# A change to a kernel

A Trainium2 kernel in raw Bass for eight cores. Each change is traced through the code before it is run; then its result is given, and at the end why.

## The inputs

From the reference program:

~~~python
D_MODEL = 1024
BATCH = 1
SEQ = 512
DEPTH = 1
MLA_HEADS = 8
MLA_NOPE = 64
MLA_ROPE = 32
MLA_V = 64
MLA_Q_RANK = 384
MLA_KV_RANK = 256
RET_HEADS = 4
RET_DK = 64
RET_DV = 128
RET_CHUNK = 128
FF_DIM = 2816
Q_BLOCK = 128
ROPE_BASE = 10000.0
NORM_EPS = 1e-6
GN_EPS = 1e-6
IN_SIZES = (MLA_Q_RANK, MLA_KV_RANK, MLA_ROPE,
            RET_HEADS * RET_DK, RET_HEADS * RET_DK, RET_HEADS * RET_DV, RET_HEADS * RET_DV,
            D_MODEL, D_MODEL)
IN_WIDTH = sum(IN_SIZES)
kernel_name = "hybrid_mla_retention_gated_macaron"
_drawn_inputs = setup_inputs
def setup_inputs(seed: int = 0) -> dict:
    key = jax.random.key(seed)
    ks = jax.random.split(key, 24)
    f32 = jnp.float32
    def w(k, shape, fan_in):
        return jax.random.normal(k, (DEPTH,) + shape, f32) * (fan_in ** -0.5)
    def gain(k, n):
        return 1.0 + 0.02 * jax.random.normal(k, (DEPTH, n), f32)
    return {
        "x": jax.random.normal(ks[0], (BATCH, SEQ, D_MODEL), f32),
        "positions": jnp.broadcast_to(jnp.arange(SEQ, dtype=jnp.int32), (BATCH, SEQ)),
        "ffn1_pre_w": gain(ks[1], D_MODEL),
        "ffn1_w1": w(ks[2], (D_MODEL, 2 * FF_DIM), D_MODEL),
        "ffn1_w2": w(ks[3], (FF_DIM, D_MODEL), FF_DIM),
        "ffn1_post_w": gain(ks[4], D_MODEL),
        "mix_pre_w": gain(ks[5], D_MODEL),
        "w_in": w(ks[6], (D_MODEL, IN_WIDTH), D_MODEL),
        "mla_q_norm_w": gain(ks[7], MLA_Q_RANK),
        "mla_w_uq": w(ks[8], (MLA_Q_RANK, MLA_HEADS * (MLA_NOPE + MLA_ROPE)), MLA_Q_RANK),
        "mla_kv_norm_w": gain(ks[9], MLA_KV_RANK),
        "mla_w_ukv": w(ks[10], (MLA_KV_RANK, MLA_HEADS * (MLA_NOPE + MLA_V)), MLA_KV_RANK),
        "ret_gn_w": gain(ks[11], RET_HEADS * RET_DV),
        "w_branch_mla": w(ks[12], (MLA_HEADS * MLA_V, D_MODEL), MLA_HEADS * MLA_V),
        "w_branch_ret": w(ks[13], (RET_HEADS * RET_DV, D_MODEL), RET_HEADS * RET_DV),
        "w_out": w(ks[14], (D_MODEL, D_MODEL), D_MODEL),
        "mix_post_w": gain(ks[15], D_MODEL),
        "ffn2_pre_w": gain(ks[16], D_MODEL),
        "ffn2_w1": w(ks[17], (D_MODEL, 2 * FF_DIM), D_MODEL),
        "ffn2_w2": w(ks[18], (FF_DIM, D_MODEL), FF_DIM),
        "ffn2_post_w": gain(ks[19], D_MODEL),
    }
def setup_inputs(seed=0):
    import zlib
    import numpy as np
    out = dict(_drawn_inputs(seed))
    spreads = {}
    factors = {'ffn1_post_w': 3.93,
     'mla_q_norm_w': 8.0,
     'mla_kv_norm_w': 8.0,
     'ret_gn_w': 32.568,
     'mix_post_w': 11.041,
     'ffn2_pre_w': 19.289,
     'ffn2_post_w': 34.744}
    for name, (base, spread) in spreads.items():
        noise = np.random.default_rng([zlib.crc32(name.encode()), seed]).standard_normal(out[name].shape)
        drawn = base * np.exp(spread * noise) if base else spread * noise
        out[name] = __import__('jax').numpy.asarray(drawn.astype(out[name].dtype))
    for name, factor in factors.items():
        out[name] = (out[name] * factor).astype(out[name].dtype)
    return out
~~~

## The kernel

This version passes the check below. Parts that the changes do not touch are left out, as marked.

~~~python
import math
import concourse.bass as bass
from concourse import mybir
F32 = mybir.dt.float32
F32R = mybir.dt.float32r
I32 = mybir.dt.int32
ACT = mybir.ActivationFunctionType
ALU = mybir.AluOpType
AX = mybir.AxisListType
CORES = 8
P = 128
D = 1024
KD = D // P
T = 512
TB = T // P
OWN = T // CORES
FF = 2816
NJ = FF // P
PART = [8, 7, 7]
PART0 = [0, 8, 15]
QR, KVR = 384, 256
NQ, NKV = QR // P, KVR // P
HEADS, NOPE, ROPE, DV = 8, 64, 32, 64
DQK = NOPE + ROPE
# ... lines 25 to 27 left out
MASKED = -1e30
HALF = D // 2
HP = HEADS // 2
# ... lines 31 to 37 stand in the diff
UF1 = 0
# ... lines 39 to 44 stand in the diff
                 ("uq", NQ, HEADS * P, 2), ("br", 4, D, 2), ("bm", 4, D, 2), ("wo", KD, D, 2)]
                + [(f"w1_{i}", KD, 4 * w, 1) for i, w in enumerate(W1_COLS)] + [("w2", NJ, D, 2)])
OWN_UNITS = [(name, k0, min(step, rows - k0), width) for name, rows, width, step in OWN_PRODUCTS
# ... lines 48 to 58 left out
SLOT_OF = [INPUT_SLOTS[n - OWN_UNIT0["uq"]] if u[0] == "uq" else
# ... lines 60 to 62 left out
PRE1, POST1, PREM, CKV = 0, 1, 3, 5
SPLIT = {POST1: 1}
CHUNKS = [KD, KD, 1, KD, KD, NKV]
FIRST_HALF = (POST1, PREM)
SQ0 = [sum(CHUNKS[:n]) for n in range(len(CHUNKS) + 1)]
# ... lines 68 to 70 left out
for _name, _n in (("pre1", KD), ("post1", KD), ("prem", KD), ("qn", NQ), ("kvn", NKV), ("gn", RH),
                  ("pre2", KD), ("eps", 1), ("eps4", 1), ("freq_m", 1), ("sign_m", 1),
                  ("freq_r", 1), ("sign_r", 1), ("half_pi", 1)):
    COLS[_name] = _at
    _at += _n
NCOLS = _at
# ... lines 77 to 89 left out
READ = {name: sum(r for _, b, r in PRODUCTS[:i + 1] if b == bank) for i, (name, bank, _) in enumerate(PRODUCTS)}
# ... lines 91 to 99 left out
def pi_parts(n):
    rest, out = 2 * math.pi, []
    for i in range(n):
        step = 2.0 ** (-9 - 12 * i)
        part = math.floor(rest / step) * step if i < n - 1 else rest
# ... lines 105 to 111 stand in the diff
    def place(name, shape, dt):
        size = (math.prod(shape[1:]) * 4 + 31) // 32 * 32
        top[0] += size
        return at(name, shape, dt, top[0] - size)
# ... lines 116 to 123 stand in the diff
    xl = place("xl", [P, KD, T], F32R)
    fo = at("fo", [P, KD, T], F32, xh_at)
    sq = [place(f"sq{s}", [P, T], F32) for s in range(2)]
    av = [place(f"av{s}", [P, T], F32) for s in range(2)]
    acc_at = top[0]
    acc = place("acc", [P, T], F32)
    rsb = place("rsb", [P, T], F32)
# ... lines 131 to 133 left out
    ones, ident, pair = cst[:, 0:P], cst[:, P:2 * P], cst[:, 2 * P:3 * P]
# ... lines 135 to 139 left out
    (rown, rhalf, qss, qrms, qrec, cqfac, mrms, mrec, hrms, hrec, fss, frms, frec) = [
        place(n, [P, 1], F32) for n in ("rown rhalf qss qrms qrec cqfac mrms mrec hrms hrec fss frms frec").split()]
# ... lines 142 to 149 stand in the diff
    turns_hi = at("turns_hi", [P, T], F32, u + 110592)
# ... lines 151 to 199 left out
    psum = nc.alloc_psum_tensor("psum", [P, 8, T], F32)
    COL, BC, SECOND = 6, 7, 3
    def g(name, i=0, rows=slice(0, P)):
        return gain[rows, COLS[name] + i:COLS[name] + i + 1]
    def gains(name, n):
        return gain[:, COLS[name]:COLS[name] + n]
    sems = ("blank_ready first0 first1 first_hi first_lo raw0 raw1 raw2 raw3 cols_landed cst_landed hi_ready "
            "lo_ready unit_used x0 x1 x2 x3 x4 x5 x6 x7 xh_ready xl_ready sq_ready acc_ready col_ready "
            "rms_ready rc_ready dg_ready bc_ready rsb_ready rscol_ready gs_ready silu_ready sgr_ready a_ready "
            "ah_ready al_ready f_copied fs_ready h_ready pos_landed preloaded half_done chain act_chain "
# ... lines 210 to 216 stand in the diff
        e.matmul(dst, lhs_hi, rhs_hi, start=start, stop=False, skip_group_check=True)
        e.matmul(dst, lhs_hi, rhs_lo, start=False, stop=False, skip_group_check=True)
        return e.matmul(dst, lhs_lo, rhs_hi, start=False, stop=stop, skip_group_check=True)
    def bank_free(e, name):
        before = READ[name] - READERS[name]
        if before:
            e.wait_ge(S[f"bank{BANK[name]}_read"], before)
    def made(e, name):
        e.wait_ge(S["made"], MADE[name])
    def frees(ins, name):
        ins.then_inc(S[f"bank{BANK[name]}_read"], 1)
    def was_read(e, name):
        e.wait_ge(S[f"bank{BANK[name]}_read"], READ[name])
    def of(name, rows=slice(0, P), cols=slice(0, T)):
        return psum[rows, BANK[name], cols]
    A, B = slice(0, OWN), slice(OWN, P)
# ... lines 233 to 239 stand in the diff
        cols = slice(UNIT // 2 * half, UNIT // 2 * (half + 1))
        e.dma_start(raw[n0][:, cols], src[:, cols]).then_inc(S[f"raw{n0}" if half else f"first{n0}"], 16)
    def split_hi_half(e, n0, half):
        cols = slice(UNIT // 2 * half, UNIT // 2 * (half + 1))
        e.wait_ge(S[f"raw{n0}" if half else f"first{n0}"], 16)
        e.activation(whi[n0][:, cols], raw[n0][:, cols], ACT.Copy).then_inc(S["hi_ready" if half else "first_hi"], 1)
    def split_lo_half(e, n0, half):
        cols = slice(UNIT // 2 * half, UNIT // 2 * (half + 1))
# ... lines 248 to 264 stand in the diff
        return whi[n0 % RING][:, P * k:P * k + P], wlo[n0 % RING][:, P * k:P * k + P]
# ... lines 266 to 272 left out
    def square(e, n, i, src, cols=slice(0, T)):
        slots = 4 if n in BY_HALVES else 2
        if i >= slots:
            e.wait_ge(S["acc_ready"], AC0[n] + i - slots + 1)
        elif n:
            e.wait_ge(S["col_ready"], n - 1 if n == PREM + 1 else n)
        if i == 2 and n == PREM:
            e.wait_ge(S["al_ready"], NJ)
        e.activation(square_at(n, i)[:, cols], src, ACT.Square).then_inc(S["sq_ready"], 1)
    def accumulate(e, n, i):
        if i == CHUNKS[n] - 1 and n in AS_IT_IS:
            return
        e.wait_ge(S["sq_ready"], SQ0[n] + i + 1)
        t = slice(0, T) if n == POST1 and i < KD - SPLIT[n] else tokens_of(n)
        src = square_at(n, i)[:, t]
        if i == 0 and n - 1 != POST1:
            if n:
                e.wait_ge(S["col_ready"], n - 1 if n == PREM + 1 else n)
            e.tensor_copy(acc[:, t], src).then_inc(S["acc_ready"], 1)
        else:
            e.wait_ge(S["acc_ready"], AC0[n] + i)
            e.tensor_tensor(acc[:, t], acc[:, t], src, ALU.add).then_inc(S["acc_ready"], 1)
# ... lines 295 to 330 left out
        elif n in (POST1, PREM + 1, CKV):
# ... lines 332 to 342 left out
    def keep_rs(e, n):
# ... lines 344 to 347 left out
        e.activation(rsb[:, t], psum[:, BC, t], ACT.Copy).then_inc(S["rsb_ready"], 1)
    PRE = ("pre1", "prem")
    def entered(s, half, k):
        return k + 1 if s == 0 else KD + KD * half + k + 1
    def enter_act(e, s, k, half=0):
        t = HALVES[half] if s else slice(0, T)
        if s == 0:
            if k == 0:
                e.wait_ge(S["cols_landed"], 16)
# ... lines 357 to 375 stand in the diff
    WARM_START = 28
    block = nc.Block()
    with block as block:
        @block.sync
        def _(sp):
            load_half(sp, wf1[0], 0, 0)
            sp.dma_start(gain[:], cols).then_inc(S["cols_landed"], 16)
            for k in range(KD):
                sp.dma_start(hres[:, k, :], x[:, k, :]).then_inc(S[f"x{k}"], 16)
# ... lines 385 to 389 left out
            load(sp, wf1[2], 2)
# ... lines 391 to 398 stand in the diff
                name, _, rows_in, width = OWN_UNITS[n]
                slot = SLOT_OF[n]
                if TURN_OF[n] > 1:
                    done, value = RELEASE[max(m for m in range(n) if SLOT_OF[m] == slot)]
                    sp.wait_ge(S[done], value)
                elif slot < EARLY_SLOTS:
                    sp.wait_ge(S["unit_used"], UM - 2 + (slot >= 2) + (slot >= 3))
                elif slot in INPUT_SLOTS:
                    sp.wait_ge(S["unit_used"], UNIT_OF["rv1"] + 1)
# ... lines 408 to 438 left out
        def _(pe):
            def first_units(s, n0, banks):
                for half in range(2 if s else 1):
                    t = HALVES[half] if s else slice(0, T)
                    lags = [LAG if s and half == 0 and c == 2 else 0 for c in range(len(banks))]
                    for step in range(KD + max(lags)):
                        if step < KD:
                            pe.wait_ge(S["xl_ready"], entered(s, half, step))
                        for c, dst in enumerate(banks):
# ... lines 448 to 451 left out
                                pe.wait_ge(S["first_lo"], n0 + c + 1)
# ... lines 453 to 459 stand in the diff
                            sum_columns(pe, (POST1 + 1, PREM)[half])
                        if s and step == CAST_AT[half]:
                            broadcast(pe, (POST1 + 1, PREM)[half])
            def unit8(n0, dst, ks=range(KD)):
                if ks[0] == 0:
# ... lines 465 to 471 stand in the diff
            for _ in range(WARM_START):
# ... lines 473 to 477 left out
            sum_columns(pe, PRE1)
# ... lines 479 to 501 stand in the diff
            for half in range(2):
                t = HALVES[half]
                pe.wait_ge(S["sq_ready"], SQ0[POST1] + KD - 2 + half)
                for j, (n, k, last) in enumerate(tiles_of):
                    if k == 0:
                        pe.wait_ge(S["lo_ready"], n + 1)
                    hi, lo = tile(n, k)
# ... lines 509 to 763 left out
        def _(act):
# ... lines 765 to 776 left out
            preload(act, ACT.Sqrt)
# ... lines 778 to 799 stand in the diff
            last_out(act, 0)
# ... lines 801 to 926 left out
            def gate(i):
                made(act, f"g{i}")
                act.wait_ge(S["h2_factor"], 1)
                if i >= 2:
                    was_read(act, f"u{i - 2}")
                w = slice(0, W1_COLS[i])
                frees(act.activation(silu2[:, i % 2, w], of(f"g{i}", cols=w), ACT.Silu, scale=hrec[:]), f"g{i}")
# ... lines 934 to 949 left out
        def _(dve):
# ... lines 951 to 955 left out
            def rotation_angle(t):
                if t == 0:
                    dve.wait_ge(S["pos_landed"], 16)
                    for i, name in enumerate(("freq_m", "freq_r")):
                        link(dve.tensor_scalar(angle[:, i, :], posi[:], g(name), None, ALU.mult))
                a = angle[:, t, :]
                magic = 1.5 * 2.0 ** 23
                link(dve.tensor_scalar(turns[:], a, 1 / (2 * math.pi), magic, ALU.mult, ALU.add))
                link(dve.tensor_scalar(turns[:], turns[:], magic, None, ALU.subtract))
                link(dve.tensor_scalar(turns_hi[:], turns[:], 1 / 4096.0, magic, ALU.mult, ALU.add))
                link(dve.tensor_scalar(turns_hi[:], turns_hi[:], magic, None, ALU.subtract))
                link(dve.scalar_tensor_tensor(out=turns[:], in0=turns_hi[:], scalar=-4096.0, in1=turns[:],
                                              op0=ALU.mult, op1=ALU.add))
                for part in pi_parts(4):
                    for src, f in ((turns_hi, 4096.0), (turns, 1.0)):
                        link(dve.scalar_tensor_tensor(out=a, in0=src[:], scalar=-part * f, in1=a,
                                                      op0=ALU.mult, op1=ALU.add))
                link(dve.tensor_scalar(a, a, 3.1415925, -3.1415925, ALU.min, ALU.max))
# ... lines 974 to 981 left out
            for k in range(KD):
                accumulate(dve, PRE1, k)
                if k in SPLIT_AT:
# ... lines 985 to 1011 stand in the diff
                t = HALVES[half]
                for k in range(KD + 2):
                    if k < KD:
                        if k == 0:
                            dve.wait_ge(S["bc_ready"], POST1 + half + 1)
                        dve.tensor_tensor(fo[:, k, t], fo[:, k, t], psum[:, (BC, SECOND)[half], t],
                                          ALU.mult).then_inc(S["fs_ready"], 1)
# ... lines 1019 to 1024 stand in the diff
                        accumulate(dve, POST1 + 1, 0)
# ... lines 1026 to 1171 left out
                dve.tensor_tensor(mg[:, part], tm[:, part], tr[:, part], ALU.add).then_inc(S["merged"], 1)
# ... lines 1173 to 1215 left out
            dve.wait_ge(S["h2_ready"], 2)
            for i in range(2):
                part = slice(QUARTER * i, QUARTER * (i + 1))
                dve.scalar_tensor_tensor(out=fin[:, part], in0=mp[:, part], scalar=frec[:], in1=h2[:, part],
                                         op0=ALU.mult, op1=ALU.add).then_inc(S["fin_ready"], 1)
        @block.gpsimd
# ... lines 1222 to 1233 stand in the diff
                accumulate(pool, PREM + k // KD, k % KD)
                if k == KD - 1:
                    pool.wait_ge(S["lo_ready"], UM + 3)
                    split_lo(pool, UM + 3)
            pool.wait_ge(S["h_ready"], 2 * KD)
            pool.tensor_copy(hown[:].rearrange("p c h t -> p h c t"),
                             hres[:, :, 0:OWN].rearrange("p (h c) t -> p h c t", h=2)).then_inc(S["ho_ready"], 1)
# ... lines 1241 to 1249 left out
def kernel(**inputs):
# ... lines 1251 to 1254 left out
    def tiles(m, col_lists):
        t = m.reshape(-1, P, m.shape[1])
# ... lines 1257 to 1270 stand in the diff
    paired = [h for c in range(HP) for h in (c, c + HP)]
    def kv_unit(name):
        kind, i = name.rstrip("0123456789"), int(name[len(name.rstrip("0123456789")):] or 0)
        if kind in ("ckv", "rk"):
# ... lines 1275 to 1285 left out
    w1, w2 = w["ffn2_w1"][0], w["ffn2_w2"][0]
# ... lines 1287 to 1299 left out
    cols = np.zeros((P, NCOLS), np.float32)
# ... lines 1301 to 1305 left out
    for name, v in (("eps", EPS), ("eps4", 4 * EPS), ("half_pi", math.pi / 2),
# ... lines 1307 to 1309 left out
                    ("sign_r", np.where(p % 64 < 32, 1.0, -1.0))):
# ... lines 1311 to 1317 stand in the diff
    for core in range(CORES):
# ... lines 1319 to 1321 left out
        mask = np.tile(np.where(lag >= 0, 0.0, MASKED), (2, 1))
        lag = lag.T.reshape(TB, P, OWN).transpose(1, 0, 2)
        decay = np.stack([np.where(lag >= 0, np.exp(np.maximum(lag, 0) * np.log(1 - 2.0 ** (-5.0 - h))), 0.0)
                          for h in range(RH)], axis=1) * RDK ** -0.5
        in_maps.append({
            "x_t": np.ascontiguousarray(w["x"][0][order].T.reshape(KD, P, T).transpose(1, 0, 2)),
            "pos_b": np.ascontiguousarray(np.broadcast_to(w["positions"][0][order][None, :], (P, T))),
# ... lines 1329 to 1335 stand in the diff
    return np.concatenate([np.concatenate([r.results[c]["out_tok"][:OWN], r.results[c]["out_tok"][OWN:]], axis=1)
                           for c in range(CORES)])[None]
~~~

## The check

Each version is built for the chip and then run in the instruction-level simulator with its race detector on. The run must end, and the outputs must be finite and agree with the reference within bounds. A version can fail by a data race, a semaphore race, a deadlock, NaN or inf, wrong values, a read of memory that it has not written, or a refusal by the build. The simulator fills memory that was never written with NaN and refuses most reads of bytes that still belong to an earlier tile. The race detector takes semaphore waits and drains, with what follows from them, as order. Queue order serves between TensorE's matmuls and transposes, except in the row-tile case below; on another engine it does not order a compute instruction's write after an earlier compute instruction's read, whatever the distance. It also counts as data races, when nothing orders them, two engines on one PSUM bank and 32-partition quadrant, reads included; two matmuls from different row tiles of one tiling mode into one bank and quadrant; and two Pool instructions in which different Q7 cores both read or both write the same 16 partitions, the cores being counted from each operand's start partition. A wait on an engine's compute instruction covers its earlier compute instructions. Most reads of SBUF or PSUM bytes last written under another tensor's name are refused, padding included.

## Change 1, to the kernel above

~~~diff
--- before.py
+++ after.py
@@ -31,7 +31,8 @@
 QUARTER = HALF // 2
 BY_COLUMN = [half * HP + c for c in range(HP) for half in range(2)]
 UNIT = KD * P
-W1_UNITS, W2_UNITS = 2 * NJ, len(PART) * KD
+PLAIN = 6
+W1_UNITS, W2_UNITS = 2 * PLAIN, len(PART) * KD
 RING = 4
 HALVES = [slice(0, T // 2), slice(T // 2, T)]
 KV_UNITS = ["ckv0", "ckv1", "kr", "rk0", "rk1", "rv0", "rv1", "rv2", "rv3", "kn", "v"]
@@ -39,6 +40,22 @@
 UM = UF1 + W1_UNITS + W2_UNITS
 U_END = UM + len(KV_UNITS)
 UNIT_OF = {name: UM + i for i, name in enumerate(KV_UNITS)}
+FAST = range(PLAIN, NJ)
+STEPS = [("p1", PLAIN), ("p5", PLAIN)]
+for _j in FAST:
+    _next = [_j + 1] if _j + 1 < NJ else []
+    STEPS += [("p6", _j), ("p2", _j), *(("p1", _n) for _n in _next), ("p7", _j), ("p3", _j),
+              *(("p5", _n) for _n in _next), ("p4", _j)]
+STEP = {name: i for i, name in enumerate(STEPS)}
+LEFT = {"p1": "a11", "p2": "a12", "p3": "s4", "p4": "a22", "p5": "s1", "p6": "s2", "p7": "s3"}
+RIGHT = {"p1": "b11", "p2": "b21", "p3": "b22", "p4": "t4", "p5": "t1", "p6": "t2", "p7": "t3"}
+MOVING = ["b11", "t1", "b21", "b22", "t2", "t3", "t4"]
+SUMS = [name for name in STEPS if LEFT[name[0]][0] == "s"]
+SUM_AT_STEP = {name: i for i, name in enumerate(SUMS)}
+WSLOTS, STAGES, LEAD = 12, 4, 9
+KH = KD // 2
+BLOCK = KH * P
+TH = T // 2
 W1_COLS = [512, 512, 384]
 W1_COL0 = [0, 512, 1024]
 OWN_PRODUCTS = ([("cqrq", KD, QR + RH * RDK, 2), ("rg", KD, RH * RDV, 4), ("gm", KD, D, 2), ("gr", KD, D, 2),
@@ -105,7 +122,7 @@
         out.append(part)
         rest -= part
     return out
-def build(nc, x, pos, wf1, wkv, wown, cols, consts, rows, mask, decay, out):
+def build(nc, x, pos, wf1, wfast, wkv, wown, cols, consts, rows, mask, decay, out):
     top = [-(-nc.sbuf_base // 128) * 128]
     def at(name, shape, dt, offset):
         return nc.alloc_sbuf_tensor_at(name, shape, dt, offset=offset)
@@ -116,8 +133,10 @@
     raw_at = top[0]
     whi_at = raw_at + 4 * UNIT * RING
     lies = [(U_END - 1 - n) % RING for n in range(RING)]
+    def lies_at(i, s):
+        return raw_at + 4 * UNIT * (RING * i + lies[s])
     place("ring", [P, 3 * RING, UNIT], F32)
-    raw, whi, wlo = ([at(f"{n}{s}", [P, UNIT], dt, raw_at + 4 * UNIT * (RING * i + lies[s])) for s in range(RING)]
+    raw, whi, wlo = ([at(f"{n}{s}", [P, UNIT], dt, lies_at(i, s)) for s in range(RING)]
                      for i, (n, dt) in enumerate((("raw", F32), ("whi", F32R), ("wlo", F32R))))
     xh_at = top[0]
     xh = place("xh", [P, KD, T], F32R)
@@ -142,8 +161,23 @@
     (mx, nmx, lsum, linv) = [place(n, [P, HP], F32) for n in ("mx", "nmx", "lsum", "linv")]
     (ysum, yss, yrms, yrec, mss, hss) = [place(n, [P, 2], F32) for n in ("ysum", "yss", "yrms", "yrec", "mss", "hss")]
     u = -(-top[0] // 64) * 64
-    ah = at("ah", [P, NJ, T], F32R, u)
-    al = at("al", [P, NJ, T], F32R, u + 45056)
+    act1 = at("act1", [P, NJ, T], F32, u)
+    al = at("al", [P, NJ, T], F32R, u)
+    ah = at("ah", [P, NJ, T], F32R, u + 45056)
+    xh0 = at("xh0", [P, KD, T], F32R, u + 12288)
+    xl0 = at("xl0", [P, KD, T], F32R, u + 28672)
+    moving_at = ([(xh_at + 4096 * i, xh_at + 16384 + 4096 * i) for i in range(4)]
+                 + [(u + 65536 + 8192 * i, u + 69632 + 8192 * i) for i in range(3)])
+    xch, xcl, xcf = ({name: at(f"{n}_{name}", [P, KH, TH], dt, a[part]) for name, a in zip(MOVING, moving_at)}
+                     for n, part, dt in (("xch", 0, F32R), ("xcl", 1, F32R), ("xcf", 1, F32)))
+    stage_at = [(u + 45056, u + 49152), (lies_at(0, 0), lies_at(0, 1)), (lies_at(0, 2), lies_at(0, 3)),
+                (lies_at(2, 2), lies_at(2, 3))]
+    stage = [[at(f"stage{i}{h}", [P, 2, BLOCK], F32, a) for h, a in enumerate(pair)] for i, pair in enumerate(stage_at)]
+    slot_w = ([u + 57344, u + 61440] + [u + 90112 + 4096 * i for i in range(4)]
+              + [lies_at(1, 0), lies_at(2, 0), lies_at(1, 1), lies_at(2, 1), lies_at(1, 2), lies_at(1, 3)])
+    wsum = [at(f"wsum{i}", [P, BLOCK], F32, a + 2048) for i, a in enumerate(slot_w)]
+    swlo = [at(f"swlo{i}", [P, BLOCK], F32R, a + 2048) for i, a in enumerate(slot_w)]
+    swhi = [at(f"swhi{i}", [P, BLOCK], F32R, a) for i, a in enumerate(slot_w)]
     hres = at("hres", [P, KD, T], F32, u + 90112)
     angle = at("angle", [P, 2, T], F32, u + 106496)
     turns = at("turns", [P, T], F32, dg_at)
@@ -210,7 +244,10 @@
             "rope_args sin_ready cos_scaled cn_scaled cnh_ready cnl_ready kr_ready kr_spread rk_ready "
             "ho_ready made own_used mask_landed dec_landed postm_landed post2_landed out_landed cq_square "
             "cq_factor cqn_ready rqT_ready q_rope max_ready exp_ready inv_ready prob_ready y_root "
-            "yg_ready merged m_square h2_ready h2_square h2_factor f_square fin_ready").split()
+            "yg_ready merged m_square h2_ready h2_square h2_factor f_square fin_ready xn_ready t_ready "
+            "xch_ready xcl_ready s_ready combo_hi combo_lo combo_used seed_p6 seed_p3 seed_p4 gate1_ready "
+            "gate2_ready p5_kept sum_ready low_ready high_ready x_again").split()
+    sems += [f"stage{i}{h}_landed" for i in range(STAGES) for h in range(2)]
     sems += [f"bank{b}_read" for b in range(8)] + [f"own{i}" for i in range(SLOTS + len(INPUT_SLOTS))]
     S = {n: nc.alloc_semaphore(n) for n in sems}
     def s3(e, lhs_hi, lhs_lo, rhs_hi, rhs_lo, dst, start, stop):
@@ -233,7 +270,9 @@
     def o_block(i, rows):
         return of(f"o{i}", rows, slice(0, 2 * P)).rearrange("p (c t) -> p c t", c=2)[:, :, rows]
     def load(e, src, n0):
-        if n0 >= RING:
+        if n0 >= W1_UNITS and n0 < W1_UNITS + RING:
+            e.wait_ge(S["combo_lo"], STEP["p4", NJ - 3 + (n0 - W1_UNITS) // 2] + 1)
+        elif n0 >= RING:
             e.wait_ge(S["lo_ready"], n0 - RING + 1)
         e.dma_start(raw[n0 % RING][:], src).then_inc(S[f"raw{n0 % RING}"], 16)
     def load_half(e, src, n0, half):
@@ -248,17 +287,117 @@
         e.wait_ge(S["hi_ready" if half else "first_hi"], n0 + 1)
         e.tensor_tensor(wlo[n0][:, cols], raw[n0][:, cols], whi[n0][:, cols].bitcast(F32),
                         ALU.subtract).then_inc(S["lo_ready" if half else "first_lo"], 1)
+    def last_step(slot):
+        return max(i for i in range(len(STEPS)) if i % WSLOTS == slot)
+    def slot_free(e, i):
+        slot = i % WSLOTS
+        if i >= WSLOTS:
+            e.wait_ge(S["combo_used"], i - WSLOTS + 1)
+        elif slot >= 6:
+            e.wait_ge(S["unit_used"], W1_UNITS - RING + 1 + (0, 0, 1, 1, 2, 3)[slot - 6])
+        elif slot >= 2:
+            e.wait_ge(S["xcl_ready"], len(MOVING))
+    def landed(e, j, half):
+        q = j - PLAIN
+        e.wait_ge(S[f"stage{q % STAGES}{half}_landed"], 16 * (q // STAGES + 1))
+    def block_of(kind, j):
+        half, i = {"a21": (0, 0), "a22": (0, 1), "a11": (1, 0), "a12": (1, 1)}[kind]
+        return stage[(j - PLAIN) % STAGES][half][:, i, :], half
+    def summed(e, p, j):
+        e.wait_ge(S["s_ready"], SUM_AT_STEP[p, j] + 1)
+    def weight_sum(e, p, j):
+        i = STEP[p, j]
+        slot_free(e, i)
+        dst = wsum[i % WSLOTS][:]
+        for half in {"p5": (0,), "p6": (1,), "p7": (0, 1), "p3": (1,)}[p]:
+            landed(e, j, half)
+        if p == "p5":
+            ins = e.tensor_tensor(dst, block_of("a21", j)[0], block_of("a22", j)[0], ALU.add)
+        elif p == "p6":
+            summed(e, "p5", j)
+            ins = e.tensor_tensor(dst, wsum[STEP["p5", j] % WSLOTS][:], block_of("a11", j)[0], ALU.subtract)
+        elif p == "p7":
+            ins = e.tensor_tensor(dst, block_of("a11", j)[0], block_of("a21", j)[0], ALU.subtract)
+        else:
+            summed(e, "p6", j)
+            ins = e.tensor_tensor(dst, block_of("a12", j)[0], wsum[STEP["p6", j] % WSLOTS][:], ALU.subtract)
+        ins.then_inc(S["s_ready"], 1)
+    def weight_hi(e, i):
+        p, j = STEPS[i]
+        slot_free(e, i)
+        if (p, j) in SUM_AT_STEP:
+            summed(e, p, j)
+            src = wsum[i % WSLOTS][:]
+        else:
+            src, half = block_of(LEFT[p], j)
+            landed(e, j, half)
+        e.activation(swhi[i % WSLOTS][:], src, ACT.Copy).then_inc(S["combo_hi"], 1)
+    def weight_lo(e, i):
+        p, j = STEPS[i]
+        e.wait_ge(S["combo_hi"], i + 1)
+        src = wsum[i % WSLOTS][:] if (p, j) in SUM_AT_STEP else block_of(LEFT[p], j)[0]
+        if p == "p5":
+            summed(e, "p6", j)
+        if p == "p6":
+            summed(e, "p3", j)
+        e.tensor_tensor(swlo[i % WSLOTS][:], src, swhi[i % WSLOTS][:].bitcast(F32),
+                        ALU.subtract).then_inc(S["combo_lo"], 1)
+    def normal_half(name):
+        ks, t = {"b11": ((0, KH), 0), "b12": ((0, KH), 1), "b21": ((KH, KD), 0), "b22": ((KH, KD), 1)}[name]
+        return hres[:, ks[0]:ks[1], HALVES[t]]
+    def moving_sum(e, name):
+        e.wait_ge(S["xn_ready"], KH if name == "t1" else KD)
+        if name == "t1":
+            ins = e.tensor_tensor(xcf["t1"][:], normal_half("b12"), normal_half("b11"), ALU.subtract)
+        elif name == "t2":
+            e.wait_ge(S["t_ready"], 1)
+            ins = e.tensor_tensor(xcf["t2"][:], normal_half("b22"), xcf["t1"][:], ALU.subtract)
+        elif name == "t3":
+            ins = e.tensor_tensor(xcf["t3"][:], normal_half("b22"), normal_half("b12"), ALU.subtract)
+        else:
+            e.wait_ge(S["t_ready"], 2)
+            ins = e.tensor_tensor(xcf["t4"][:], normal_half("b21"), xcf["t2"][:], ALU.subtract)
+        ins.then_inc(S["t_ready"], 1)
+    def moving_hi(e, name):
+        if name[0] == "b":
+            e.wait_ge(S["xn_ready"], KH if name == "b11" else KD)
+        else:
+            e.wait_ge(S["t_ready"], int(name[1]))
+        src = normal_half(name) if name[0] == "b" else xcf[name][:]
+        e.activation(xch[name][:], src, ACT.Copy).then_inc(S["xch_ready"], 1)
+    def moving_lo(e, name):
+        e.wait_ge(S["xch_ready"], MOVING.index(name) + 1)
+        if name in ("t1", "t2"):
+            e.wait_ge(S["t_ready"], {"t1": 2, "t2": 4}[name])
+        src = normal_half(name) if name[0] == "b" else xcf[name][:]
+        e.tensor_tensor(xcl[name][:], src, xch[name][:].bitcast(F32), ALU.subtract).then_inc(S["xcl_ready"], 1)
+    def region(p, j):
+        cols = HALVES[j % 2]
+        return {"p1": psum[:, 5, cols], "p2": psum[:, 5, cols], "p6": psum[:, j % 2, HALVES[1]],
+                "p7": psum[:, j % 2, HALVES[1]], "p3": psum[:, j % 2, HALVES[0]], "p4": psum[:, 2, cols],
+                "p5": psum[:, 3, cols]}[p]
+    def step_done(e, p, j):
+        e.wait_ge(S["combo_used"], STEP[p, j] + 1)
+    def pair_before(e, sem, j):
+        if j - 2 >= PLAIN:
+            e.wait_ge(S[sem], j - 2 - PLAIN + 1)
     def split_hi(e, n0):
         if n0 >= U_END:
             return
         e.wait_ge(S[f"raw{n0 % RING}"], 16 * (n0 // RING + 1))
         if n0 >= RING:
             e.wait_ge(S["unit_used"], n0 - RING + 1)
+        if W1_UNITS <= n0 < W1_UNITS + RING:
+            e.wait_ge(S["combo_used"], last_step(6 + (0, 2, 4, 5)[n0 - W1_UNITS]) + 1)
         e.activation(whi[n0 % RING][:], raw[n0 % RING][:], ACT.Copy).then_inc(S["hi_ready"], 1)
     def split_lo(e, n0):
         if n0 >= U_END:
             return
         e.wait_ge(S["hi_ready"], n0 + 1)
+        if W1_UNITS <= n0 < W1_UNITS + 2:
+            e.wait_ge(S["combo_used"], last_step(7 + 2 * (n0 - W1_UNITS)) + 1)
+        elif W1_UNITS <= n0 < W1_UNITS + RING:
+            e.wait_ge(S["combo_lo"], len(STEPS))
         e.tensor_tensor(wlo[n0 % RING][:], raw[n0 % RING][:], whi[n0 % RING][:].bitcast(F32),
                         ALU.subtract).then_inc(S["lo_ready"], 1)
     def tile(n0, k):
@@ -357,19 +496,20 @@
             e.wait_ge(S[f"x{k}"], 16)
         else:
             e.wait_ge(S["h_ready"], KD * half + k + 1)
-        e.activation(xh[:, k, t], hres[:, k, t], ACT.Copy, scale=g(PRE[s], k)).then_inc(S["xh_ready"], 1)
+        e.activation((xh if s else xh0)[:, k, t], hres[:, k, t], ACT.Copy, scale=g(PRE[s], k)).then_inc(S["xh_ready"], 1)
         if s and half:
             square(e, PREM + 1, k, hres[:, k, t], t)
     def enter_dve(e, s, k, half=0):
         t = HALVES[half] if s else slice(0, T)
         e.wait_ge(S["xh_ready"], entered(s, half, k))
-        e.scalar_tensor_tensor(out=xl[:, k, t], in0=hres[:, k, t], scalar=g(PRE[s], k),
-                               in1=xh[:, k, t].bitcast(F32), op0=ALU.mult, op1=ALU.subtract).then_inc(S["xl_ready"], 1)
+        e.scalar_tensor_tensor(out=(xl if s else xl0)[:, k, t], in0=hres[:, k, t], scalar=g(PRE[s], k),
+                               in1=(xh if s else xh0)[:, k, t].bitcast(F32), op0=ALU.mult, op1=ALU.subtract).then_inc(S["xl_ready"], 1)
     def last_out(e, half):
         t = HALVES[half]
         src = psum[:, 5 - half, t]
         square(e, POST1 + half, KD - 1 if half == 0 else 0, src, t)
         e.activation(fo[:, KD - 1, t], src, ACT.Copy, scale=g("post1", KD - 1)).then_inc(S["f_copied"], 1)
+    F_BANK = [4, 5, 0, 5, 4, 5, 4]
     SPLIT_AT = (1, 5)
     SUM_AT, CAST_AT = (1, 3), (4, 6)
     LAG = 2
@@ -391,8 +531,24 @@
             sp.dma_start(cst[:], consts).then_inc(S["cst_landed"], 16)
             load(sp, wf1[3], 3)
             sp.dma_start(posi[:], pos).then_inc(S["pos_landed"], 16)
-            for n in range(RING, UM):
+            for n in range(RING, W1_UNITS):
                 load(sp, wf1[n], n)
+            for j in FAST:
+                q = j - PLAIN
+                if q >= STAGES:
+                    sp.wait_ge(S["combo_lo"], STEP["p4", j - STAGES] + 1)
+                elif q == 1 or q == 2:
+                    sp.wait_ge(S["lo_ready"], W1_UNITS - RING + 2 * q)
+                elif q == 3:
+                    sp.wait_ge(S["unit_used"], W1_UNITS)
+                for half in range(2):
+                    sp.dma_start(stage[q % STAGES][half][:], wfast[q, :, half]).then_inc(
+                        S[f"stage{q % STAGES}{half}_landed"], 16)
+            for n in range(W1_UNITS, UM):
+                load(sp, wf1[n], n)
+                if n == W1_UNITS + 2 * RING:
+                    sp.wait_ge(S["combo_used"], len(STEPS))
+                    sp.dma_start(hres[:], x).then_inc(S["x_again"], 16)
             for n in range(UM, UM + RING):
                 load(sp, wkv[n - UM], n)
             def own(n):
@@ -453,7 +609,8 @@
                             if k == (0 if s else KD // 2) and half == 0:
                                 pe.wait_ge(S["lo_ready"], n0 + c + 1)
                             hi, lo = tile(n0 + c, k)
-                            mm = s3(pe, hi, lo, xh[:, k, t], xl[:, k, t], psum[:, dst, t], k == 0, k == KD - 1)
+                            mm = s3(pe, hi, lo, (xh if s else xh0)[:, k, t], (xl if s else xl0)[:, k, t],
+                                    psum[:, dst, t], k == 0, k == KD - 1)
                             if k == KD - 1 and (half or not s):
                                 mm.then_inc(S["unit_used"], 1)
                         if s and step == SUM_AT[half]:
@@ -465,7 +622,8 @@
                     pe.wait_ge(S["lo_ready"], n0 + 1)
                 for k in ks:
                     hi, lo = tile(n0, k)
-                    mm = s3(pe, hi, lo, xh[:, k, :], xl[:, k, :], dst, k == 0, k == KD - 1)
+                    mm = s3(pe, hi, lo, (xh if n0 >= UM else xh0)[:, k, :], (xl if n0 >= UM else xl0)[:, k, :],
+                            dst, k == 0, k == KD - 1)
                 if ks[-1] == KD - 1:
                     mm.then_inc(S["unit_used"], 1)
             pe.wait_ge(S["blank_ready"], 1)
@@ -479,23 +637,58 @@
             unit8(3, psum[:, 3, :], range(1, 3))
             broadcast(pe, PRE1)
             unit8(3, psum[:, 3, :], range(3, KD))
-            for j in range(2, NJ):
+            for j in range(2, PLAIN):
                 for up, done in enumerate(("gs_ready", "a_ready")):
                     pe.wait_ge(S[done], j - 1)
                     unit8(2 * j + up, psum[:, j % 2 + 2 * up, :])
+            def product(p, j):
+                i = STEP[p, j]
+                pe.wait_ge(S["combo_lo"], i + 1)
+                pe.wait_ge(S["xcl_ready"], MOVING.index(RIGHT[p]) + 1)
+                if p == "p1":
+                    pair_before(pe, "gate1_ready", j)
+                elif p == "p5":
+                    pe.wait_ge(S["a_ready"], PLAIN)
+                    pair_before(pe, "p5_kept", j)
+                elif p in ("p6", "p2"):
+                    pe.wait_ge(S["seed_p6"], j - PLAIN + 1)
+                elif p in ("p7", "p3"):
+                    pe.wait_ge(S["seed_p3"], j - PLAIN + 1)
+                else:
+                    pe.wait_ge(S["seed_p4"], j - PLAIN + 1)
+                slot = i % WSLOTS
+                for k in range(KH):
+                    w = slice(P * k, P * k + P)
+                    mm = s3(pe, swhi[slot][:, w], swlo[slot][:, w], xch[RIGHT[p]][:, k, :], xcl[RIGHT[p]][:, k, :],
+                            region(p, j), k == 0 and p in ("p1", "p5"), k == KH - 1)
+                mm.then_inc(S["combo_used"], 1)
+            for p, j in STEPS:
+                product(p, j)
             nb = W1_UNITS
-            for m in range(KD - 1):
-                if m >= 2:
-                    pe.wait_ge(S["sq_ready"], SQ0[POST1] + m - 1)
+            for part, tiles_in in enumerate(PART):
+                for k in range(tiles_in):
+                    j = PART0[part] + k
+                    pe.wait_ge(S["al_ready"], j + 1)
+                    for m in range(2):
+                        n0 = nb + 2 * part + m
+                        if k == 0:
+                            pe.wait_ge(S["lo_ready"], n0 + 1)
+                        if j == 0 and m == 1:
+                            pe.wait_ge(S["gate1_ready"], len(FAST))
+                        hi, lo = tile(n0, k)
+                        mm = s3(pe, hi, lo, ah[:, j, :], al[:, j, :], psum[:, F_BANK[m], :], j == 0, j == NJ - 1)
+                        if k == tiles_in - 1:
+                            mm.then_inc(S["unit_used"], 1)
+            for m in range(2, KD - 1):
+                if m >= 3:
+                    pe.wait_ge(S["sq_ready"], SQ0[POST1] + F_BANK[:m].index(F_BANK[m], m - 3 if m > 4 else 0) + 1)
                 for part, tiles_in in enumerate(PART):
                     n0 = nb + 3 * m + part
                     pe.wait_ge(S["lo_ready"], n0 + 1)
-                    if m < 2:
-                        pe.wait_ge(S["al_ready"], PART0[part] + tiles_in)
                     for k in range(tiles_in):
                         j = PART0[part] + k
                         hi, lo = tile(n0, k)
-                        mm = s3(pe, hi, lo, ah[:, j, :], al[:, j, :], psum[:, 4 + m % 2, :], j == 0, j == NJ - 1)
+                        mm = s3(pe, hi, lo, ah[:, j, :], al[:, j, :], psum[:, F_BANK[m], :], j == 0, j == NJ - 1)
                     mm.then_inc(S["unit_used"], 1)
             n0 = nb + 3 * (KD - 1)
             tiles_of = [(n0 + part, k, k == n - 1) for part, n in enumerate(PART) for k in range(n)]
@@ -778,22 +971,107 @@
             root(act, PRE1, D)
             preload(act, ACT.Silu)
             keep_rs(act, PRE1)
-            for j in range(NJ):
-                c = j % 2
+            def silu(j):
+                act.wait_ge(S["gs_ready"], j + 1)
+                act.activation(sq[j % 2][:], sq[j % 2][:], ACT.Silu).then_inc(S["silu_ready"], 1)
+            for j in range(2):
                 split_hi(act, 4 + 2 * j)
-                act.wait_ge(S["gs_ready"], j + 1)
-                act.activation(sq[c][:], sq[c][:], ACT.Silu).then_inc(S["silu_ready"], 1)
+                silu(j)
                 split_hi(act, 5 + 2 * j)
-                act.wait_ge(S["a_ready"], j + 1)
-                act.activation(ah[:, j, :], av[c][:], ACT.Copy).then_inc(S["ah_ready"], 1)
-            for m in range(KD - 1):
+            silu(2)
+            split_hi(act, 8)
+            moving_hi(act, "b11")
+            split_hi(act, 9)
+            moving_hi(act, "t1")
+            moving_hi(act, "b21")
+            moving_hi(act, "b22")
+            silu(3)
+            split_hi(act, 10)
+            moving_hi(act, "t2")
+            split_hi(act, 11)
+            weight_hi(act, 0)
+            weight_hi(act, 1)
+            moving_hi(act, "t3")
+            silu(4)
+            moving_hi(act, "t4")
+            for i in range(2, 6):
+                weight_hi(act, i)
+            silu(5)
+            for i in range(6, LEAD):
+                weight_hi(act, i)
+            def seed(sem, p, j, dst):
+                step_done(act, p, j)
+                act.activation(region(dst, j), region(p, j), ACT.Copy).then_inc(S[sem], 1)
+            def a_hi(j):
+                if j < 4:
+                    act.wait_ge(S["combo_lo"], STEP["p4", NJ - STAGES] + 1)
+                elif j >= 6:
+                    act.wait_ge(S["combo_used"], last_step((j - 6) // 2) + 1 if j < 10 else len(STEPS))
+                if j < PLAIN:
+                    act.wait_ge(S["a_ready"], j + 1)
+                else:
+                    act.wait_ge(S["low_ready"], j - PLAIN + 1)
+                    act.wait_ge(S["high_ready"], j - PLAIN + 1)
+                act.activation(ah[:, j, :], act1[:, j, :], ACT.Copy).then_inc(S["ah_ready"], 1)
+            for i, (p, j) in enumerate(STEPS):
+                if p == "p1":
+                    if j - PLAIN < 2:
+                        act.wait_ge(S["gs_ready"], j - 1)
+                    pair_before(act, "sum_ready", j)
+                    seed("seed_p6", "p1", j, "p6")
+                elif p == "p6":
+                    seed("seed_p3", "p6", j, "p3")
+                elif p == "p5":
+                    step_done(act, p, j)
+                    act.wait_ge(S["col_ready"], PRE1 + 1)
+                    pair_before(act, "sum_ready", j)
+                    act.activation(acc[:, HALVES[j % 2]], region("p5", j), ACT.Copy).then_inc(S["p5_kept"], 1)
+                elif p == "p7":
+                    if j - PLAIN < 2:
+                        act.wait_ge(S["a_ready"], PLAIN)
+                    pair_before(act, "low_ready", j)
+                    seed("seed_p4", "p7", j, "p4")
+                elif p == "p2":
+                    step_done(act, p, j)
+                    if j - PLAIN < 2:
+                        act.wait_ge(S["sgr_ready"], PLAIN)
+                    pair_before(act, "low_ready", j)
+                    act.activation(sq[j % 2][:, HALVES[0]], region("p2", j), ACT.Silu).then_inc(S["gate1_ready"], 1)
+                elif p == "p3":
+                    act.wait_ge(S["sum_ready"], j - PLAIN + 1)
+                    pair_before(act, "high_ready", j)
+                    act.activation(sq[j % 2][:, HALVES[1]], av[j % 2][:, HALVES[0]], ACT.Silu).then_inc(S["gate2_ready"], 1)
+                if i + LEAD < len(STEPS):
+                    weight_hi(act, i + LEAD)
+                elif i + LEAD - len(STEPS) in (0, 2, 4, 6):
+                    split_hi(act, W1_UNITS + (i + LEAD - len(STEPS)) // 2)
+                else:
+                    a_hi((i + LEAD - len(STEPS)) // 2)
+            u0 = W1_UNITS
+            a_hi(4)
+            for j in range(5, 15):
+                a_hi(j)
+            split_hi(act, u0 + 4)
+            split_hi(act, u0 + 5)
+            for j in range(15, NJ):
+                a_hi(j)
+            split_hi(act, u0 + 6)
+            split_hi(act, u0 + 7)
+            def f_out(m):
+                src = psum[:, F_BANK[m], :]
+                act.activation(fo[:, m, :], src, ACT.Copy, scale=g("post1", m)).then_inc(S["f_copied"], 1)
+                square(act, POST1, m, src)
+            act.wait_ge(S["unit_used"], u0 + 6)
+            f_out(0)
+            split_hi(act, u0 + 8)
+            f_out(1)
+            split_hi(act, u0 + 9)
+            for m in range(2, KD - 1):
                 u0 = W1_UNITS + 3 * m
                 split_hi(act, u0 + 4)
                 split_hi(act, u0 + 5)
                 act.wait_ge(S["unit_used"], u0 + 3)
-                src = psum[:, 4 + m % 2, :]
-                act.activation(fo[:, m, :], src, ACT.Copy, scale=g("post1", m)).then_inc(S["f_copied"], 1)
-                square(act, POST1, m, src)
+                f_out(m)
                 split_hi(act, u0 + 6)
             preload(act, ACT.Sqrt)
             act.wait_ge(S["half_done"], 1)
@@ -985,27 +1263,106 @@
                     split_lo(dve, 2 + SPLIT_AT.index(k))
             invert(dve, PRE1)
             dve.wait_ge(S["rsb_ready"], 1)
-            for j in range(NJ):
-                c = j % 2
+            def gate(j):
                 dve.wait_ge(S["unit_used"], 2 * j + 1)
                 if j >= 2:
                     dve.wait_ge(S["a_ready"], j - 1)
-                dve.tensor_tensor(sq[c][:], psum[:, c, :], rsb[:], ALU.mult).then_inc(S["gs_ready"], 1)
-                split_lo(dve, 4 + 2 * j)
+                    dve.wait_ge(S["sgr_ready"], j - 1)
+                dve.tensor_tensor(sq[j % 2][:], psum[:, j % 2, :], rsb[:], ALU.mult).then_inc(S["gs_ready"], 1)
+            def gated(j):
                 dve.wait_ge(S["sgr_ready"], j + 1)
                 dve.wait_ge(S["unit_used"], 2 * j + 2)
-                dve.tensor_tensor(av[c][:], psum[:, 2 + c, :], av[c][:], ALU.mult).then_inc(S["a_ready"], 1)
+                dve.tensor_tensor(act1[:, j, :], psum[:, 2 + j % 2, :], av[j % 2][:], ALU.mult).then_inc(S["a_ready"], 1)
+            def normalise(k):
+                dve.wait_ge(S["xl_ready"], KD)
+                dve.scalar_tensor_tensor(out=hres[:, k, :], in0=hres[:, k, :], scalar=g("pre1", k), in1=rsb[:],
+                                         op0=ALU.mult, op1=ALU.mult).then_inc(S["xn_ready"], 1)
+            for j in range(2):
+                gate(j)
+                split_lo(dve, 4 + 2 * j)
+                gated(j)
                 split_lo(dve, 5 + 2 * j)
+            for k in range(KH):
+                normalise(k)
+            gate(2)
+            for k in range(KH, KD):
+                normalise(k)
+            split_lo(dve, 8)
+            moving_lo(dve, "b11")
+            gated(2)
+            split_lo(dve, 9)
+            gate(3)
+            moving_lo(dve, "t1")
+            moving_lo(dve, "b21")
+            split_lo(dve, 10)
+            moving_lo(dve, "b22")
+            gated(3)
+            split_lo(dve, 11)
+            moving_lo(dve, "t2")
+            gate(4)
+            weight_lo(dve, 0)
+            moving_lo(dve, "t3")
+            moving_lo(dve, "t4")
+            gated(4)
+            for i in range(1, 6):
+                weight_lo(dve, i)
+            gate(5)
+            weight_lo(dve, 6)
+            gated(5)
+            for i in range(7, LEAD):
+                weight_lo(dve, i)
+            def high(j):
+                dve.wait_ge(S["gate2_ready"], j - PLAIN + 1)
+                dve.tensor_tensor(act1[:, j, HALVES[1]], sq[j % 2][:, HALVES[1]], av[j % 2][:, HALVES[1]],
+                                  ALU.mult).then_inc(S["high_ready"], 1)
+            def a_lo(j):
                 dve.wait_ge(S["ah_ready"], j + 1)
-                dve.tensor_tensor(al[:, j, :], av[c][:], ah[:, j, :].bitcast(F32), ALU.subtract).then_inc(S["al_ready"], 1)
-            for m in range(KD - 1):
+                dve.tensor_tensor(al[:, j, :], act1[:, j, :], ah[:, j, :].bitcast(F32), ALU.subtract).then_inc(S["al_ready"], 1)
+            for i, (p, j) in enumerate(STEPS):
+                if p == "p3":
+                    step_done(dve, p, j)
+                    if j - PLAIN < 2:
+                        dve.wait_ge(S["a_ready"], PLAIN)
+                    pair_before(dve, "high_ready", j)
+                    dve.wait_ge(S["p5_kept"], j - PLAIN + 1)
+                    dve.tensor_tensor(av[j % 2][:].rearrange("p (h t) -> p h t", h=2),
+                                      psum[:, j % 2, :].rearrange("p (h t) -> p h t", h=2),
+                                      acc[:, None, HALVES[j % 2]].broadcast_to([P, 2, TH]),
+                                      ALU.add).then_inc(S["sum_ready"], 1)
+                elif p == "p4":
+                    high(j)
+                    step_done(dve, p, j)
+                    dve.wait_ge(S["gate1_ready"], j - PLAIN + 1)
+                    dve.tensor_tensor(act1[:, j, HALVES[0]], sq[j % 2][:, HALVES[0]], region("p4", j),
+                                      ALU.mult).then_inc(S["low_ready"], 1)
+                if i + LEAD < len(STEPS):
+                    weight_lo(dve, i + LEAD)
+                elif i + LEAD - len(STEPS) in (1, 3, 5, 7):
+                    split_lo(dve, W1_UNITS + (i + LEAD - len(STEPS)) // 2)
+                elif i + LEAD > len(STEPS):
+                    a_lo((i + LEAD - len(STEPS)) // 2 - 1)
+            for j in range(4, 15):
+                a_lo(j)
+            u0 = W1_UNITS
+            split_lo(dve, u0 + 4)
+            split_lo(dve, u0 + 5)
+            for j in range(15, NJ):
+                a_lo(j)
+            split_lo(dve, u0 + 6)
+            split_lo(dve, u0 + 7)
+            rotation_angle(0)
+            accumulate(dve, POST1, 0)
+            split_lo(dve, u0 + 8)
+            accumulate(dve, POST1, 1)
+            split_lo(dve, u0 + 9)
+            for m in range(2, KD - 1):
                 u0 = W1_UNITS + 3 * m
                 split_lo(dve, u0 + 4)
                 split_lo(dve, u0 + 5)
                 accumulate(dve, POST1, m)
                 split_lo(dve, u0 + 6)
-                if m in (1, 3):
-                    rotation_angle(m // 2)
+                if m == 3:
+                    rotation_angle(1)
             accumulate(dve, POST1, KD - 1)
             invert(dve, POST1)
             for half in range(2):
@@ -1019,6 +1376,8 @@
                     if k >= 2:
                         enter_dve(dve, 1, k - 2, half)
                     if k < KD:
+                        if half == 0 and k == 0:
+                            dve.wait_ge(S["x_again"], 16)
                         dve.wait_ge(S["fs_ready"], KD * half + k + 1)
                         dve.tensor_tensor(hres[:, k, t], hres[:, k, t], fo[:, k, t], ALU.add).then_inc(S["h_ready"], 1)
                     if half == 0 and k == 4:
@@ -1222,12 +1581,26 @@
         def _(pool):
             pool.memset(rsb[:], 0.0).then_inc(S["blank_ready"], 1)
             pool.wait_ge(S["rsb_ready"], 1)
-            for j in range(NJ):
-                c = j % 2
+            def scaled(j):
                 pool.wait_ge(S["silu_ready"], j + 1)
                 if j >= 2:
-                    pool.wait_ge(S["al_ready"], j - 1)
-                pool.tensor_tensor(av[c][:], sq[c][:], rsb[:], ALU.mult).then_inc(S["sgr_ready"], 1)
+                    pool.wait_ge(S["a_ready"], j - 1)
+                pool.tensor_tensor(av[j % 2][:], sq[j % 2][:], rsb[:], ALU.mult).then_inc(S["sgr_ready"], 1)
+            scaled(0)
+            scaled(1)
+            moving_sum(pool, "t1")
+            scaled(2)
+            moving_sum(pool, "t2")
+            weight_sum(pool, *SUMS[0])
+            scaled(3)
+            moving_sum(pool, "t3")
+            moving_sum(pool, "t4")
+            scaled(4)
+            for name in SUMS[1:4]:
+                weight_sum(pool, *name)
+            scaled(5)
+            for name in SUMS[4:]:
+                weight_sum(pool, *name)
             split_lo(pool, UM + 1)
             split_lo(pool, UM + 2)
             for k in range(2 * KD):
@@ -1257,14 +1630,22 @@
         return [np.ascontiguousarray(t[:, :, c].transpose(1, 0, 2).reshape(P, -1)) for c in col_lists]
     def ffn_units(w1, w2):
         order = []
-        for j in range(NJ):
+        for j in range(PLAIN):
             order += [np.arange(P * j, P * j + P), FF + np.arange(P * j, P * j + P)]
         units = np.zeros((W1_UNITS + W2_UNITS, P, UNIT), w1.dtype)
         units[:W1_UNITS] = tiles(w1, order)
         for part, (k0, n) in enumerate(zip(PART0, PART)):
-            units[W1_UNITS + part::len(PART), :, :n * P] = tiles(
+            at_unit = [W1_UNITS + (2 * part + m if m < 2 else len(PART) * m + part) for m in range(KD)]
+            units[at_unit, :, :n * P] = tiles(
                 w2[P * k0:P * (k0 + n)], [np.arange(P * m, P * m + P) for m in range(KD)])
         return units
+    def ffn_pairs(w1):
+        pairs = np.zeros((len(FAST), P, 2, 2, BLOCK), w1.dtype)
+        for q, j in enumerate(FAST):
+            up, down = tiles(w1, [FF + P * j + np.arange(P), P * j + np.arange(P)])
+            pairs[q, :, 0] = up.reshape(P, 2, BLOCK)
+            pairs[q, :, 1] = down.reshape(P, 2, BLOCK)
+        return pairs
     w_in, uq, ukv = w["w_in"][0], w["mla_w_uq"][0], w["mla_w_ukv"][0]
     at = np.cumsum([0, QR, KVR, ROPE, RH * RDK, RH * RDK, RH * RDV, RH * RDV, D, D])
     half = ROPE // 2
@@ -1311,7 +1692,7 @@
         cols[:, COLS[name]] = v
     consts = np.concatenate([np.ones((P, P)), np.eye(P), p[:, None] % OWN == p[None, :] % OWN], axis=1).astype(np.float32)
     rows = np.stack([np.repeat(w[key][0].reshape(2, HALF), OWN, axis=0) for key in ("mix_post_w", "ffn2_post_w")], axis=1)
-    shared = {"w_ffn1": ffn_units(w["ffn1_w1"][0], w["ffn1_w2"][0]),
+    shared = {"w_ffn1": ffn_units(w["ffn1_w1"][0], w["ffn1_w2"][0]), "w_pairs": ffn_pairs(w["ffn1_w1"][0]),
               "w_kv": np.stack([kv_unit(n) for n in KV_UNITS]), "w_own": own_units,
               "cols": cols, "consts": consts, "rows": np.ascontiguousarray(rows)}
     in_maps = []
@@ -1329,7 +1710,7 @@
             "mask": mask.astype(np.float32), "decay": decay.astype(np.float32), **shared})
     nc = bacc.Bacc("TRN2", target_bir_lowering=False, num_devices=CORES)
     args = [nc.dram_tensor(n, in_maps[0][n].shape, mybir.dt.from_np(in_maps[0][n].dtype), kind="ExternalInput").ap()
-            for n in ("x_t", "pos_b", "w_ffn1", "w_kv", "w_own", "cols", "consts", "rows", "mask", "decay")]
+            for n in ("x_t", "pos_b", "w_ffn1", "w_pairs", "w_kv", "w_own", "cols", "consts", "rows", "mask", "decay")]
     args.append(nc.dram_tensor("out_tok", (P, HALF), F32, kind="ExternalOutput").ap())
     build(nc, *args)
     r = run(nc, in_maps, core_ids=list(range(CORES)))
~~~

### Trace

1. The diff in order.
 - Constants: `PLAIN = 6`, `FAST = range(6, 22)`, a `STEPS` list of seven products per j, 12 weight slots, 4 stages, `LEAD = 9`.
 - SBUF: `act1`, `al`, `ah`, `xh0`, `xl0`, `xch/xcl/xcf`, `stage`, `wsum/swlo/swhi` laid over the ring, xh/xl and hres.
 - Semaphores: new ones for seeds, gates, sums, stages and `x_again`.
 - Helpers: `load`, `split_hi`, `split_lo` get extra waits; `region` places products in PSUM banks 0, 1, 2, 3, 5.
 - sync: ring loads to 12, then paired stages, then w2 units and a reload of hres.
 - PE: plain j to 5, then `product`, then w2 products in `F_BANK`.
 - ACT, DVE, Pool: rewritten loops. Host: `ffn_pairs` and reordered units.

2. Is the algebra right? Row 1 is gate (stage half 1), row 2 is up (half 0). s1=a21+a22, s2=s1-a11, s3=a11-a21, s4=a12-s2; t1=b12-b11, t2=b22-t1, t3=b22-b12, t4=b21-t2. p1+p2 is gate over tokens 0-255. p1+p6 is seeded into the p3 region; with p3 and the kept p5 it is gate over 256-511. p1+p6+p7 with p4 (sign folded into t4) is up low; with p5 it is up high. DVE's sum adds `acc` to both halves of bank j%2, giving exactly those two. The algebra closes.

3. Do matmuls add onto the ACT seeds? The Trainium skill says ScalarE writes leave the written-bits alone, and a matmul without the first flag adds where the bit is set. `unit8(2 * j + up, psum[:, j % 2 + 2 * up, :])` wrote all 512 columns of banks 0, 1, 2 for j up to 5. After that only `k == 0 and p in ("p1", "p5")` clears, in banks 5 and 3. Bits in 0, 1, 2 stay set, so the seeds are added to. p2_j follows p1_j with no other p1 between (STEPS: p1_6, p5_6, p6_6, p2_6, p1_7, p7_6, p3_6, p5_7, p4_6, p6_7), so bank 5 bits survive for p2. Closed.

4. Do the overlays hold? xh0 sits at u+12288, so `act1[:, j]` for j below 6 ends at 12288 and does not touch it; j from 6 is written after combo products, behind all plain units. `al[:, j]` lies on `act1[:, j]`, written by the instruction that reads it, after ACT's `ah_ready`. `ah` j below 4 covers stage 0 (u+45056 to 53248); its last user is q=12, j=18, and `a_hi` waits `STEP["p4", NJ - STAGES]`, j=18. `ah` j=6,7 covers slot 0 at u+57344, waited by `last_step(0)`. Weight slots 2-5 cover hres; `xcl_ready >= 7` comes after the last hres reads, and the x reload waits `combo_used` for all steps. Closed on the printed lines.

5. Is there a circular wait? Take DVE's `weight_lo` of p6_8 (index 16), issued at loop step 7; it waits for the sum of p3_8 (index 20). Pool's `slot_free(20)` needs `combo_used >= 9`, the p4_6 product at index 8. That needs `seed_p4` 1, done by ACT at step 5, and combo_lo 9, from the pre-loop `range(7, LEAD)`. ACT's step 6 needs `sum_ready`, which DVE gave at its own step 6. No cycle there. Elsewhere `weight_hi(i + LEAD)` needs `combo_used` at i-2, an index already passed. Closed for these.

6. Bank 5 across engines. `"p1": psum[:, 5, cols], "p2": psum[:, 5, cols]` with `cols = HALVES[j % 2]`: consecutive j share bank 5 by column halves, over all 128 partitions. What keeps ACT's read of one half from PE's write of the other?
 - PE after p2_6 (index 3) issues p1_7 (index 4). Its waits are combo_lo 5, xcl_ready 1 and `pair_before(pe, "gate1_ready", 7)`. The last tests `7 - 2 >= PLAIN`, 5 >= 6, false: no wait.
 - ACT at p2_6 does `step_done(act, p, j)`, combo_used 4, then reads `region("p2", 6)`, bank 5 columns 0-255, giving gate1_ready 1.
 - p1_7 writes bank 5 columns 256-511 from its first matmul.
 
 Is there a hidden order? combo_lo 5 comes from `weight_lo(4)`, emitted before DVE's STEPS loop; its `weight_hi(4)` comes before ACT's. Neither can follow gate1 of j=6. In reverse, ACT waits only for combo_used 4, which p1_7 (5) is not needed for. The two are unordered.

7. A middle trip: j=12. p1_13 waits gate1_ready for j=11 (value 13-2-6+1 = 6), while ACT reads p2_12 for gate1_ready 7. p1_13's weights, index 46, were prepared when the ACT and DVE loops stood at step 37, before p2_12 at index 45. Unordered again. The last pair, p2_20 with p1_21, is the same. The Trainium skill states that a bank collision is counted per bank × quadrant and that disjoint columns of the bank still collide.

8. Bank j%2: ACT's `seed("seed_p4", "p7", j, "p4")` reads HALVES[1] after `step_done` of p7_6 (combo_used 6). PE's next product is p3_6, into HALVES[0] of the same bank, waiting only `seed_p3 >= 1`, which ACT gave earlier. So p3_6 can write bank 0 while ACT reads it. A second collision, for every j.

9. Bank 2: ACT's seed of p4_7 writes HALVES[1] after `pair_before(act, "low_ready", 7)`, which waits for nothing at j=7. DVE's low(6) reads bank 2 HALVES[0] after p4_6. ACT also waits on p7_7, but p7_7's seed_p3 wait does not depend on low_ready. From the lines a third unordered pair remains possible. Bank 3 differs: p5_{j+1} follows p6_j's and p7_j's seed waits, and ACT issued its p5_j read before `seed_p3` j, so a wait on that covers it. Bank 3 closes.

10. Operand legality: DVE's sum takes one PSUM input and the SBUF `acc`; low takes one PSUM input; Pool touches SBUF only; ACT's PSUM writes are fp32. The hres reload lands under the name hres, and DVE waits `x_again >= 16` before adding. No refusal follows.

11. Weighing. Values, written-bits, overlays and the traced waits hold. The column-half sharing of banks 5 and j%2 guards each half by j-2 but leaves the other half's bank neighbour free. The earliest is p1_7 against ACT's gate1 read of p2_6 in bank 5: no semaphore separates them, PE issues it next, and the check counts two engines on one bank and quadrant as a data race. The forecast is a PSUM bank conflict, met in the first fast block, before any output.

Verdict before the run: it fails with a data race (chance of passing: 7 in 100).

### Result

The version failed with a data race.

~~~text
PsumBankConflict: PSUM bank conflict (core 0): Activation READ(psum) and the earlier PE WRITE(psum) both use PSUM bank 5, partitions 0-31, and nothing orders them: the earlier instruction is PE instruction #381 and engine Activation is only synchronized with PE instructions through #369.
Prior Instruction I-952 :  PE Matmult out=[dt.float32@psum_set+2816:[[4096, 128], [1, 256]]] in=[dt.float32r@xch_b11_106_set+768:[[1024, 128], [1, 256]], dt.float32r@swlo4_151_set+384:[[512, 128], [1, 128]]] start_tensor_calc=False stop_tensor_calc=True tile_size=(128, 128) tile_position=(0, 0)  update:S[combo_used]++1
Current Instruction I-4325 : ACT Activation wait:S[sgr_ready]>=6 out=[dt.float32@sq0_65_set:[[512, 128], [1, 256]]] in=[dt.float32@psum_set+2560:[[4096, 128], [1, 256]], 0, 1, 0] func=ActivationFunctionType.Silu  update:S[gate1_ready]++1
~~~

## Trying a fix

Step 6 found this: ACT's Silu read at +2560 is p2_6, PE #381 at +2816 with `swlo4` is p1_7, both bank 5. Alternating banks 4 and 5 separates them. Steps 8 and 9 show siblings: p3 must await `seed_p4`, and the p7 seed the previous `low_ready`.

~~~diff
--- before.py
+++ after.py
@@ -374,5 +374,5 @@
     def region(p, j):
         cols = HALVES[j % 2]
-        return {"p1": psum[:, 5, cols], "p2": psum[:, 5, cols], "p6": psum[:, j % 2, HALVES[1]],
+        return {"p1": psum[:, 4 + j % 2, cols], "p2": psum[:, 4 + j % 2, cols], "p6": psum[:, j % 2, HALVES[1]],
                 "p7": psum[:, j % 2, HALVES[1]], "p3": psum[:, j % 2, HALVES[0]], "p4": psum[:, 2, cols],
                 "p5": psum[:, 3, cols]}[p]
@@ -653,5 +653,5 @@
                 elif p in ("p6", "p2"):
                     pe.wait_ge(S["seed_p6"], j - PLAIN + 1)
-                elif p in ("p7", "p3"):
+                elif p == "p7":
                     pe.wait_ge(S["seed_p3"], j - PLAIN + 1)
                 else:
@@ -1030,5 +1030,6 @@
                     if j - PLAIN < 2:
                         act.wait_ge(S["a_ready"], PLAIN)
-                    pair_before(act, "low_ready", j)
+                    if j > PLAIN:
+                        act.wait_ge(S["low_ready"], j - PLAIN)
                     seed("seed_p4", "p7", j, "p4")
                 elif p == "p2":
~~~

Each bank of p1 and p2 is rewritten only after `gate1_ready` of j-2. For w2, the p6_21 wait on `seed_p6` covers the last bank 4 read. p3_j now follows the p7_j seed, and bank 2 is seeded after the previous low. The new waits name work earlier in every engine's order, so no cycle appears. The remaining risk is an untraced overlay race or a left-out user of bank 4. Chance of passing: 77 in 100.

The patched version failed with a data race.

~~~text
RaceCondition: Single-core race (core 0)
WRITE(ah_103) without proper synchronization with prior op WRITE(ah_103) which is Activation instruction #264, but this WRITE is only synchronized with Activation instructions through #260.
Prior Instruction I-4929 : ACT Activation wait:S[a_ready]>=5 out=[dt.float32r@ah_103_set+2048:[[11264, 128], [1, 512]]] in=[dt.float32@act1_101_set+2048:[[11264, 128], [1, 512]], 0, 1, 0] func=ActivationFunctionType.Copy  update:S[ah_ready]++1
Current Instruction I-4931 : ACT Activation wait:S[a_ready]>=5 out=[dt.float32r@ah_103_set+2048:[[11264, 128], [1, 512]]] in=[dt.float32@act1_101_set+2048:[[11264, 128], [1, 512]], 0, 1, 0] func=ActivationFunctionType.Copy  update:S[ah_ready]++1
~~~

### A second try, on top of the first

The bank conflict of the first try is gone; another fault it hid now shows. Both instructions are ACT copies at `ah` +2048, that is 4 x 512, tile j=4, each waiting `a_ready` for 5: `a_hi(4)` is issued twice. `STEPS` has 2 + 15 x 7 + 5 = 112 entries and `LEAD` is 9, so `i + LEAD - len(STEPS)` runs 0 to 8 at the end. Values 0, 2, 4, 6 split units; 1, 3, 5, 7 and also 8 reach the `else`, giving tiles 0 to 4. The added line `a_hi(4)` after the loop repeats tile 4 with no order, and puts `ah_ready` one ahead of every later tile. Each tile needs one copy. DVE's tail needs no change: it makes tiles 0 to 3 in its loop and starts after it at 4. Dropping the separate call keeps the order.

~~~diff
--- before.py
+++ after.py
@@ -1050,5 +1050,4 @@
                     a_hi((i + LEAD - len(STEPS)) // 2)
             u0 = W1_UNITS
-            a_hi(4)
             for j in range(5, 15):
                 a_hi(j)
~~~

ACT now copies tiles 0 to 21 once each, so `ah_ready` of j + 1 again means tile j, and no copy meets its own repeat. Nothing waits for a 23rd count: `a_lo(21)` asks for 22. Unit splits keep their order. What remains is the w2 part, not yet run: bank reuse through `F_BANK`, square slots and the hres reload, all of which close on the printed lines, with some of the square code left out. Chance of passing: 80 in 100.

The patched version passed the check.

The run confirms the patch, which was not run on a chip. It cures the reported bank 5 conflict and the repeated tile 4. The two waits for bank j % 2 and bank 2 were not tested alone. It gives up the overlap of p3_j with the p4 seed's read, and of that seed with the previous low read. No further place to mend shows in the printed lines.

## Why change 1 failed

The deciding rule is bank times 32-partition quadrant, disjoint columns included; it stands in the check and on the Trainium skill's PSUM page. Before the change, w1 products took banks `j % 2` and `j % 2 + 2`, each rewritten only after `gs_ready` or `a_ready` of j-2. The page measured a TensorE write overlapping a ScalarE read as an error with mostly wrong read data. Not run on a chip here.

The second fault falls under another rule: between compute instructions queue order serves only between TensorE's matmuls and transposes, except in the row-tile case, so two ACT writes of the same bytes need a wait or an explicit drain. The repeat also spoils a count. `a_lo(4)` may start at the first copy's `ah_ready` and write `al[:, 4]` over `act1[:, 4]` while the repeat reads it. The repeat's count then lets `a_lo(5)` start before tile 5 is copied. Both can give wrong values.

The trace in hindsight. Step 6 decided the first message. No numbered step found the second fault, the repeated `a_hi(4)`. Step 1 only notes that the loops are rewritten.

Step 4 closes the overlay of `al` on `act1`, and step 11 says that values and overlays hold. The repeated `a_hi(4)` makes both false: tile 4 of `act1` can be overwritten while the repeat reads it, and `ah_ready` runs one ahead for the tiles after it.

Two phrases about waits are also false. Step 6: "ACT waits only for combo_used 4". The read also waits `sgr_ready` 6, a Pool count that `scaled(5)` gives without p1_7, so the pair stays unordered.

Step 8: "waiting only `seed_p3 >= 1`". p3_6 also waits combo_lo 7 and xcl_ready 4. Both are given without ACT's read, so its collision follows from the code all the same. In the patched version p3 falls to the `seed_p4` branch.

Step 9's doubt about bank 2 is also real in the printed waits. In the patched version ACT's p7 seed waits `low_ready` of j-1.

No run reported either of these two, and none tested its wait alone.

To carry over. When two in-flight products share a PSUM bank by column halves, test each guard against every read and write of the other half by another engine, because the hazard is the bank and quadrant and not the columns. When a loop's tail hands work to a later loop, count its last index, so that no tile is made twice.
